# Attention and convolution mixer layer with top-4 routed experts and norms

A Trainium2 kernel in raw Bass, and a series of changes to it. Each change is traced through the code, then its result is given.

Weights stream in units through a ring: the sync queue loads `raw`, ScalarE makes the fp16 high part `whi`, VectorE and Pool share the low part `wlo`, and TensorE forms each product from three fp16 matmuls. After the mixer, a loop of `T + 3` steps pipelines eight token tiles: normalised rows are split and transposed through PSUM banks 4 and 5, the router picks four of 32 experts per token, and `place` computes slots for a table in device memory. `make_items` on VectorE and `count_items` on TensorE then turn the expert counts into work items of at most 256 rows. Each item gathers its rows, runs the up and down products with a clipped, sigmoid-gated activation, and scatter-adds into `y_rows`, which a final norm reads. Everything is ordered by hand-counted semaphores such as `dch`, whose waits in the items start from `DCH0 = 8`.

## The inputs

The reference program's inputs, by name, type and shape:

~~~text
x: float32 [1, 1024, 1024]
g_mix: float32 [1, 1024]
w_in: float32 [1, 1024, 1792]
b_in: float32 [1, 1792]
sinks: float32 [1, 8]
w_dw: float32 [1, 31, 512]
b_dw: float32 [1, 512]
ln_g: float32 [1, 512]
ln_b: float32 [1, 512]
g_attn_out: float32 [1, 512]
g_conv_out: float32 [1, 512]
w_out: float32 [1, 1024, 1024]
b_out: float32 [1, 1024]
g_ffn: float32 [1, 1024]
w_router: float32 [1, 1024, 32]
b_router: float32 [1, 32]
w1: float32 [1, 32, 1024, 2048]
b1: float32 [1, 32, 2048]
w2: float32 [1, 32, 1024, 1024]
b2: float32 [1, 32, 1024]
g_final: float32 [1024]
~~~

## The kernel

This version passes the check below. Parts that the changes do not touch are left out, as marked.

~~~python
import concourse.bass as bass
from concourse import mybir
from contextlib import ExitStack
F32 = mybir.dt.float32
F16 = mybir.dt.float16
BF16 = mybir.dt.bfloat16
U32 = mybir.dt.uint32
I32 = mybir.dt.int32
ALU = mybir.AluOpType
ACT = mybir.ActivationFunctionType
AXX = mybir.AxisListType.X
P = 128
SEQ = 1024
D = 1024
T = SEQ // P
KC = D // P
HEADS, KV, HD = 8, 2, 64
GROUP = HEADS // KV
CW = 512
CT = CW // P
TAPS = 31
NE, TOPK = 32, 4
HALF = 512
UNIT = KC * HALF
KV_UNIT = KC * 256
RING = 3
RAW_SLOT, RAW_BACK = (0, 1, 2, 3, 4, 2), (6, 6, 3, 6, 6, 3)
MIX_UNITS = 6
W1_UNITS, W2_UNITS = 4, 2
ITEM_UNITS = W1_UNITS + W2_UNITS
ITEM_ROWS = 256
WIDTHS = (64, 96, 128, 144, 160, 176, 192, 208, 224, 240, 256)
ITEMS = NE + SEQ * TOPK // ITEM_ROWS
EXTRA = ITEMS - NE
DVE_TOKENS = 704
PARTS = 3
GLU_EVERY = 22
XR = 6
FEW = 16
SPARE = ITEM_ROWS
DVE_SPLIT = 2560
W_SCALE, X_SCALE = 64.0, 16.0
Z_SCALE = W_SCALE * X_SCALE
LIMIT, ALPHA = 7.0, 1.702
EPS = 1e-5
SCORE_SCALE = HD ** -0.5
OUT_SCALE = X_SCALE * D ** 0.5
PARAMS = {}
# ... lines 49 to 53 left out
N_PARAMS = _at
CONSTS = {}
# ... lines 56 to 61 left out
N_CONSTS = _at
def hymba_layer_kernel(nc, x, w_units, w_kv, params, rows, b_v, b_router, w_router, b1, b2, consts, table0, zeros, out):
    h_rows = nc.dram_tensor("h_rows", (SEQ + SPARE, D), F32, kind="Internal").ap()
    y_rows = nc.dram_tensor("y_rows", (SEQ + SPARE, D), F32, kind="Internal").ap()
    table = nc.dram_tensor("slot_table", (NE * SEQ, 2), U32, kind="Internal").ap()
    ctx = ExitStack()
    with ctx:
        def sem(name):
            return ctx.enter_context(nc.semaphore(name))
        raw = ctx.enter_context(nc.sbuf_tensor("raw", [P, RING, UNIT], F32))
        whi = ctx.enter_context(nc.sbuf_tensor("whi", [P, RING, UNIT], F16))
        wlo = ctx.enter_context(nc.sbuf_tensor("wlo", [P, RING, UNIT], F16))
        KB = 256
        arena = ctx.enter_context(nc.sbuf_tensor("arena", [P, 111 * KB + 192], F32))
        ps = ctx.enter_context(nc.psum_tensor("ps", [P, 8, HALF], F32))
# ... lines 77 to 89 left out
        A, B, C, DD, G, E, K = 0, 32 * KB, 56 * KB, 65 * KB, 81 * KB, 93 * KB, 101 * KB
# ... lines 91 to 195 left out
        W_LAST = 3 * ITEMS
# ... lines 197 to 211 left out
        r_in, xr_in, xb_p, out_pe, x2_d, x2sq, rs2_p, h_d, hh_a, hl_d, tr_pe, hth, htl = (sem(n) for n in (
            "route_consts", "xr_loaded", "xb_done", "out_done", "x2_done", "x2_squared", "x2_rstd", "h_done", "h_hi_done", "h_lo_done", "h_transposed", "ht_hi_done", "ht_lo_done"))
        h_st, acc_st = [sem(f"h_stored{i}") for i in range(2)], [sem(f"acc_stored{i}") for i in range(XR)]
        xr_s = [sem(f"xr_loaded{i}") for i in range(XR)]
        rt_pe, ra, ea, gt_pe, rc, gb_pe, acc_d, scat = (sem(n) for n in (
            "router_done", "route_step", "gate_exp", "gates_transposed", "gates_t_copied", "gate_bias_done", "acc_done", "slots_stored"))
        rb = sem("slot_step")
        init = sem("tables_initialised")
        cnt_pe, it_d, st_pe, row_pe, items_ready = (sem(n) for n in ("counts_done", "item_step", "starts_done", "item_rows_done", "items_ready"))
        b1_in, b1_t, idx_in, lists_ready, clr = sem("b1_loaded"), sem("b1_tables"), sem("lists_loaded"), sem("lists_ready"), sem("expert_cleared")
        used, xt_ready, xt_hd, t_done = (sem(n) for n in ("units_used", "xt_ready", "xt_hi_done", "rows_transposed"))
        ig, is_, xg_in = sem("idx_gather"), sem("idx_scatter"), [sem("rows_gathered0"), sem("rows_gathered1")]
        dch, sig_a, ahi_a, yd, ysc = sem("dve_expert_step"), sem("sigmoid_done"), sem("act_hi_done"), sem("y_done"), [sem("y_scattered0"), sem("y_scattered1")]
        f_in = [sem(f"final_loaded{i}") for i in range(T)]
        gf_in, f_sq, f_rs, f_d, f_st = (sem(n) for n in ("g_final_loaded", "final_squared", "final_rstd", "final_done", "final_stored"))
        block = ctx.enter_context(nc.Block())
        def unit_cols(u):
            return KV_UNIT if u == 3 else UNIT
        def proj_reader(n):
            if n < 16:
                c, r = n // 4, n % 4
                return (ev_a, 2 * c + r + 1) if r < 2 else (ev_d, 2 * c + r - 1)
            return (ev_a, 8 + n - 15) if n < 26 else (ev_d, 8 + n - 25)
        def wait_mix_unit_used(e, u):
            e.wait_ge(*((proj, (8, 16, 24, 28)[u]) if u < 4 else (out_pe, 2 * T)))
        def wait_split(e, u):
            e.wait_ge(lo_dve, u + 1)
            e.wait_ge(lo_pool, u + 1)
        def chunks_of(bank):
            return ps[:, bank, :].bitcast(F16).rearrange("p (k c) -> p k c", c=P)
        def split_hi(e, src, slot, n):
            e.activation(whi[:, slot, 0:n], src[:, 0:n], ACT.Copy, scale=W_SCALE).then_inc(hi_done, 1)
# ... lines 244 to 250 left out
        def split_lo(e, src, slot, a, b, done):
            e.scalar_tensor_tensor(out=wlo[:, slot, a:b], in0=src[:, a:b], scalar=W_SCALE,
                                   in1=whi[:, slot, a:b], op0=ALU.mult, op1=ALU.subtract).then_inc(done, 1)
        def mixer_split(e, u):
            slot, n = u % RING, unit_cols(u)
            if u >= RING:
                wait_mix_unit_used(e, u - RING)
            if e is act_engine[0]:
                e.wait_ge(raw_full[slot], 16 * (u // RING + 1))
                split_hi(e, raw_slots[slot], slot, n)
            else:
                e.wait_ge(hi_done, u + 1)
                cut = DVE_SPLIT * n // UNIT
                if e is dve_engine[0]:
                    split_lo(e, raw_slots[slot], slot, 0, cut, lo_dve)
                else:
                    split_lo_pool(e, u + 1, raw_slots[slot], slot, cut, n)
        act_engine, dve_engine, pool_engine = [None], [None], [None]
        def all_stored(e, slots):
            for s, done in enumerate(slots):
                e.wait_ge(done, 16 * len(range(s, T, len(slots))))
        def after_waits(e):
            e.sem_inc(step_pool if e is pool_engine[0] else step_dve, 1)
        def item_hi(e, i, v):
            e.wait_ge(used, i * ITEM_UNITS + (v - 2))
# ... lines 276 to 281 left out
        def item_lo_dve(e, i, v):
            e.wait_ge(hi_done, i * ITEM_UNITS + (MIX_UNITS + v + 1))
            split_lo(e, raw_slots[RAW_SLOT[v % ITEM_UNITS]], v % RING, 0, DVE_SPLIT, lo_dve)
        def item_lo_pool(e, i, v):
            e.wait_ge(hi_done, i * ITEM_UNITS + (MIX_UNITS + v + 1))
            after_waits(e)
            split_lo_pool(e, i * ITEM_UNITS + (MIX_UNITS + v + 1), raw_slots[RAW_SLOT[v % ITEM_UNITS]], v % RING, DVE_SPLIT, UNIT)
        DCH0 = 8
        CLIPPED, MADE, SPLIT = (4, 11, 19, 27), (7, 15, 23, 31), (12, 20, 28, 32)
        items_flat = items.rearrange("p a b -> p (a b)")
        N_CONST_DMAS = 16 * 4
        @block.sync
        def _(e):
# ... lines 295 to 315 left out
            load_unit(2)
            e.dma_start(table, table0).then_inc(init, 16)
            e.dma_start(h_rows[SEQ:SEQ + SPARE, :], zeros).then_inc(init, 16)
            e.dma_start(y_rows[SEQ:SEQ + SPARE, :], zeros).then_inc(init, 16)
            for u in range(3, 8):
                load_unit(u)
# ... lines 322 to 324 left out
            def load_residual(t):
                if t >= XR:
                    e.wait_ge(acc_st[t % XR], 16 * (t // XR))
                e.dma_start(xr[:, t % XR, :], x[t * P:(t + 1) * P, :]).then_inc(xr_s[t % XR], 16)
            load_residual(0)
            load_residual(1)
            e.wait_ge(ms_pe, 4)
            e.dma_start(b2_sb[0:NE, :], b2).then_inc(r_in, 16)
            e.dma_start(wr, w_router).then_inc(r_in, 16)
            e.wait_ge(mhi_a, 4 * CT)
            e.wait_ge(mlo_p, 4 * CT)
            e.dma_start(b1_sb.rearrange("p a b -> p (a b)"), b1).then_inc(b1_in, 16)
            def first_item(v):
                if RAW_SLOT[v] < RING:
                    for s in (hi_done, lo_dve, lo_pool):
                        e.wait_ge(s, MIX_UNITS + v + 1 - RAW_BACK[v])
                e.dma_start(raw_slots[RAW_SLOT[v]], w_units[MIX_UNITS - 1 + v]).then_inc(raw_full[RAW_SLOT[v]], 16)
            for t in range(T + 3):
                if t + 2 < T:
                    load_residual(t + 2)
                if 1 <= t <= T:
                    e.wait_ge(hl_d, t)
                    e.dma_start(h_rows[(t - 1) * P:t * P, :], h_pair_f[:, (t - 1) % 2, :]).then_inc(h_st[(t - 1) % 2], 16)
                if t == T + 2:
                    e.wait_ge(scat, 16 * TOPK * T)
                    src = table.rearrange("(x s p) w -> p x s w", p=P, s=SEQ // P)
                    for blk in range(2):
                        e.dma_start(idx_all[:, 0:NE, blk, :], src[:, :, blk, :]).then_inc(idx_in, 16)
                    e.wait_ge(items_ready, 1)
                    last_item = e.value_load(items_flat[0:1, W_LAST:W_LAST + 1], min_val=NE - 1, max_val=ITEMS - 1)
                    with e.If(last_item > NE - 1):
                        for k in range(NE, ITEMS):
                            row = e.value_load(items_flat[0:1, ITEMS + k:ITEMS + k + 1], min_val=0, max_val=(NE - 1) * SEQ + 3 * ITEM_ROWS)
                            src = table[bass.ds(row, ITEM_ROWS), :].rearrange("(b p) w -> p b w", p=P)
                            e.dma_start(idx_all[:, k, :, :], src).then_inc(idx_in, 16)
                        e.wait_ge(idx_in, 32 + 16 * EXTRA)
                        e.sem_inc(lists_ready, 1)
                    with e.Else():
                        e.wait_ge(idx_in, 32)
                        e.sem_inc(lists_ready, 1)
                if t == T:
                    first_item(2)
                if t == T + 1:
                    for s in range(2, XR):
                        e.wait_ge(acc_st[s], 16)
                    first_item(3)
                if t >= 3:
                    e.wait_ge(acc_d, 2 * (t - 2))
                    e.dma_start(y_rows[(t - 3) * P:(t - 2) * P, :], xr[:, (t - 3) % XR, :]).then_inc(acc_st[(t - 3) % XR], 16)
            def item_weights(i, expert, first=0):
                for v in range(first, ITEM_UNITS):
                    for s in (hi_done, lo_dve, lo_pool):
                        e.wait_ge(s, i * ITEM_UNITS + (MIX_UNITS + v + 1 - RAW_BACK[v]))
                    src = w_units[bass.ds(expert * ITEM_UNITS + (MIX_UNITS - 1 + v), 1)].rearrange("a p n -> p (a n)")
                    e.dma_start(raw_slots[RAW_SLOT[v]], src).then_inc(raw_full[RAW_SLOT[v]], 16)
            e.wait_ge(gb_pe, 2 * T)
            e.wait_ge(hl_d, T)
            e.wait_ge(rt_pe, T)
            for blk in range(2):
                e.wait_ge(xg_in[blk], 16)
            first_item(4)
            first_item(5)
            with e.Fori(1, NE) as i:
                item_weights(i, i)
            e.wait_ge(items_ready, 1)
            last_item = e.value_load(items_flat[0:1, W_LAST:W_LAST + 1], min_val=NE - 1, max_val=ITEMS - 1)
            with e.If(last_item > NE - 1):
                with e.Fori(NE, last_item + 1) as i:
                    expert = e.value_load(items_flat[0:1, bass.ds(i, 1)], min_val=0, max_val=NE - 1)
                    item_weights(i, expert)
            e.nop()
            for s in (hi_done, lo_dve, lo_pool):
                e.wait_ge(s, last_item * ITEM_UNITS + (MIX_UNITS + ITEM_UNITS))
            e.dma_start(g_final, rows[3]).then_inc(gf_in, 16)
            e.wait_ge(ysc[0], last_item * 16 + 32)
            e.wait_ge(ysc[1], last_item * 16 + 32)
            for t in range(T):
                e.dma_start(fin[:, t, :], y_rows[t * P:(t + 1) * P, :]).then_inc(f_in[t], 16)
            for t in range(T):
                e.wait_ge(f_d, t + 1)
                e.dma_start(out[t * P:(t + 1) * P, :], fin[:, t, :]).then_inc(f_st, 16)
            e.wait_ge(f_st, 16 * T)
        @block.tensor
        def _(e):
            def product(out_ap, l_hi, l_lo, r_hi, r_lo, start, stop):
                e.matmul(out_ap, l_hi, r_hi, start=start, stop=False)
                e.matmul(out_ap, l_hi, r_lo, start=False, stop=False)
                return e.matmul(out_ap, l_lo, r_hi, start=False, stop=stop)
            e.wait_ge(id_in, 16)
# ... lines 414 to 449 left out
            def channel_mean(bank, src, done):
                for j in range(CT):
                    last = e.matmul(ps[:, bank, :], mean_w, src[:, j, :], start=(j == 0), stop=(j == CT - 1))
                last.then_inc(done, 1)
# ... lines 454 to 501 left out
            def branch_meansq(i):
                e.wait_ge(csq_a, CT * (i + 1))
                e.wait_ge(*((ve_d, 1) if i == 0 else (mse_d, i)))
                channel_mean(7, sq, ms_pe)
# ... lines 506 to 528 left out
            def parts_t(row_pair, bank):
# ... lines 530 to 533 left out
                return last
            def h_t(t):
                e.wait_ge(hl_d, t + 1)
                if t == 0:
                    e.wait_ge(pta, 2 * T)
                    e.wait_ge(ptd, 2 * T)
                else:
                    e.wait_ge(htl, t)
                    e.wait_ge(hth, t)
                last = parts_t(h_pair[:, t % 2, :], 4)
                last.then_inc(tr_pe, 1)
            def router(t):
                e.wait_ge(htl, t + 1)
# ... lines 547 to 556 left out
            def positions(t):
                e.wait_ge(ra, 11 * (t + 1))
                for s in range(t):
                    e.matmul(ps[:, 6, NE:2 * NE], ones_b, mb[:, s, :], start=(s == 0), stop=False)
                e.matmul(ps[:, 6, NE:2 * NE], before_b, mb[:, t, :], start=(t == 0), stop=True)
                e.transpose(ps[0:NE, 6, P:2 * P], gates_g, cs["ident"]).then_inc(gt_pe, 1)
            def gate_bias(t, half):
                e.wait_ge(rc, t + 1)
                if t == 0 and half == 0:
                    e.wait_ge(mse_d, 4)
                elif half or t:
                    e.wait_ge(acc_d, 2 * t + half)
                if t == T - 1 and half == 0:
                    e.wait_ge(items_ready, 1)
                e.matmul(ps[:, 7, :], gt_sb[0:NE, :], b2_sb[0:NE, half * HALF:(half + 1) * HALF],
                         start=True, stop=True).then_inc(gb_pe, 1)
            def count_items():
                e.wait_ge(rc, T)
                e.wait_ge(acc_d, 2 * (T - 1))
                for t in range(T):
                    last = e.matmul(ps[0:NE, 6, 2 * P:2 * P + 1], mb[:, t, :], ones_b[:, 0:1], start=(t == 0), stop=(t == T - 1))
                last.then_inc(cnt_pe, 1)
                e.wait_ge(it_d, 4)
                e.matmul(ps[0:NE, 6, 2 * P + 2:2 * P + 3], cs["before"][0:NE, 0:NE], xe[0:NE, :], start=True, stop=True).then_inc(st_pe, 1)
                e.wait_ge(it_d, 18)
                e.matmul(ps[0:1, 7, 0:4 * ITEMS], cs["ones"][0:NE, 0:1], itm[0:NE, :, :].rearrange("p a b -> p (a b)"),
                         start=True, stop=True).then_inc(row_pe, 1)
            for t in range(T + 3):
                if t == T + 2:
                    count_items()
                if t < T:
                    out_half(t, 0)
                if t == 0:
                    branch_meansq(3)
                if t == 1:
                    e.wait_ge(r_in, 32)
                if 2 <= t <= T + 1:
                    positions(t - 2)
                if 3 <= t:
                    gate_bias(t - 3, 0)
                if 1 <= t <= T:
                    h_t(t - 1)
                if t < T:
                    out_half(t, 1)
                if 3 <= t:
                    gate_bias(t - 3, 1)
                if 1 <= t <= T:
                    router(t - 1)
            def rows_t(block, banks):
                return parts_t(xg_pair[:, block, :], banks)
            def transpose_rows(i, n):
                e.wait_ge(xg_in[0], i * 16 + 32)
                e.wait_ge(xg_in[1], i * 16 + 32)
                e.wait_ge(dch, i * 32 + (DCH0 + CLIPPED[2]))
                with e.If(n > P):
                    rows_t(1, 0)
                rows_t(0, 6).then_inc(t_done, 1)
            def up(u, width):
                slot, pair = u % RING, 2 * (u % 2)
                for tile in range(4):
                    for k in range(KC):
                        at = k * HALF + tile * P
                        last = product(ps[:, pair + tile // 2, (tile % 2) * ITEM_ROWS:(tile % 2) * ITEM_ROWS + width],
                                       whi[:, slot, at:at + P], wlo[:, slot, at:at + P],
                                       xt_hi[:, k, 0:width], xt_lo[:, k, 0:width], k == 0, k == KC - 1)
                last.then_inc(used, 1)
            def all_up(i, width):
                for u in range(W1_UNITS):
                    e.wait_ge(lo_dve, i * ITEM_UNITS + (MIX_UNITS + u + 1))
                    e.wait_ge(lo_pool, i * ITEM_UNITS + (MIX_UNITS + u + 1))
                    if u >= 2:
                        e.wait_ge(dch, i * 32 + (DCH0 + CLIPPED[u - 2]))
                    up(u, width)
            def by_width(n, widths, body):
# ... lines 631 to 633 left out
                mid = len(widths) // 2
                with e.If(n <= widths[mid - 1]):
                    by_width(n, widths[:mid], body)
                    e.nop()
                with e.Else():
                    by_width(n, widths[mid:], body)
                    e.nop()
            def down(half, blk, first, last_k):
                slot = (W1_UNITS + half) % RING
                for k in range(first, last_k):
                    at = k * HALF
                    toks = slice(blk * P, (blk + 1) * P)
                    last = product(ps[:, 4 + 2 * half + blk, :], act_hi[:, k, toks], act_lo[:, k, toks],
                                   whi[:, slot, at:at + HALF], wlo[:, slot, at:at + HALF], k == 0, k == KC - 1)
                return last
            def item(i, n_last):
                n = e.value_load(items_flat[0:1, bass.ds(i + 2 * ITEMS, 1)], min_val=0, max_val=ITEM_ROWS)
                e.wait_ge(xt_ready, i + 1)
                by_width(n, WIDTHS, lambda w: all_up(i, w))
                if not n_last:
                    n_next = e.value_load(items_flat[0:1, bass.ds(i + (2 * ITEMS + 1), 1)], min_val=0, max_val=ITEM_ROWS)
                    transpose_rows(i, n_next)
                for half in range(W2_UNITS):
                    e.wait_ge(lo_dve, i * ITEM_UNITS + (MIX_UNITS + W1_UNITS + half + 1))
                    e.wait_ge(lo_pool, i * ITEM_UNITS + (MIX_UNITS + W1_UNITS + half + 1))
                    if half == 0:
                        e.wait_ge(dch, i * 32 + (DCH0 + SPLIT[2]))
                    elif not n_last:
                        e.wait_ge(xt_ready, i + 2)
                    with e.If(n > P):
                        down(half, 1, 0, KC - 2)
                    down(half, 0, 0, KC - 2)
                    if half == 0:
                        e.wait_ge(dch, i * 32 + (DCH0 + SPLIT[3]))
                    with e.If(n > P):
                        down(half, 1, KC - 2, KC)
                    down(half, 0, KC - 2, KC).then_inc(used, 1)
            e.wait_ge(items_ready, 1)
            last_item = e.value_load(items_flat[0:1, W_LAST:W_LAST + 1], min_val=NE - 1, max_val=ITEMS - 1)
            e.wait_ge(xg_in[0], 16)
            e.wait_ge(xg_in[1], 16)
            e.wait_ge(dch, DCH0)
            rows_t(1, 0)
            rows_t(0, 4).then_inc(t_done, 1)
            with e.Fori(0, last_item) as i:
                item(i, False)
            item(last_item, True)
        @block.scalar
        def _(e):
# ... lines 683 to 697 left out
            def tap_products(ms):
                for m in ms:
# ... lines 700 to 704 left out
                    if m >= PARTS:
                        before = products[m - PARTS]
                        e.wait_ge(tap_p, before[0] * TAPS + before[1] + 1)
                    e.activation(tap_part[:, m % PARTS, :], cu[c][:, DVE_TOKENS + k:SEQ + k], ACT.Copy,
                                 scale=par["w_dw"][:, c * TAPS + k:c * TAPS + k + 1]).then_inc(tap_m, 1)
            for n in range(26):
# ... lines 711 to 752 left out
            def root(h, k):
                e.wait_ge(*((ve_d, k) if k <= 2 else (mse_d, k - 2)))
                e.activation(rs[:, h, :], rs[:, h, :], ACT.Sqrt).then_inc(root_a, 1)
# ... lines 756 to 762 left out
            def swish_squares(h):
                for j in range(CT):
                    e.wait_ge(s_d, CT * h + j + 1)
                    e.activation(sq[:, j, :], conv[:, j, h * HALF:(h + 1) * HALF], ACT.Square).then_inc(csq_a, 1)
            def head_squares(h):
                e.wait_ge(og_a, 8 * (h + 1))
                e.wait_ge(ms_pe, 2 + h)
                for j in range(CT):
                    e.activation(sq[:, j, :], heads[h][:, j, :], ACT.Square).then_inc(csq_a, 1)
# ... lines 772 to 814 left out
            def h_hi(t):
                e.wait_ge(tr_pe, t + 1)
                if t:
                    e.wait_ge(rt_pe, t)
                e.activation(ht_hi, chunks_of(4), ACT.Copy).then_inc(hth, 1)
            for t in range(T + 1):
# ... lines 821 to 830 left out
                if t < T:
                    e.wait_ge(h_d, t + 1)
                    if t >= 2:
                        e.wait_ge(tr_pe, t - 1)
                        e.wait_ge(h_st[t % 2], 16 * (t // 2))
                    e.activation(h_pair[:, t % 2, 0:D], h_sb, ACT.Copy).then_inc(hh_a, 1)
            mixer_split(e, 7)
            mixer_split(e, 8)
            def rows_hi(i):
                e.wait_ge(t_done, i + 1)
                e.activation(xt_hi[:, :, 0:P], chunks_of(6), ACT.Copy).then_inc(xt_hd, 1)
            def sigmoid(i, u):
                e.wait_ge(dch, i * 32 + (DCH0 + CLIPPED[u]))
                e.activation(sig, glu, ACT.Sigmoid, scale=ALPHA / Z_SCALE).then_inc(sig_a, 1)
            def act_high(i, u):
                e.wait_ge(dch, i * 32 + (DCH0 + MADE[u]))
                e.activation(act_hi[:, 2 * u:2 * u + 2, :], act, ACT.Copy).then_inc(ahi_a, 1)
            def item(i, n_last):
                for u in range(3):
# ... lines 850 to 854 left out
                if not n_last:
                    rows_hi(i + 1)
                    for v in (6, 7, 8):
                        item_hi(e, i, v)
            e.wait_ge(items_ready, 1)
            last_item = e.value_load(items_flat[0:1, W_LAST:W_LAST + 1], min_val=NE - 1, max_val=ITEMS - 1)
            e.wait_ge(t_done, 1)
# ... lines 862 to 871 left out
        def _(e):
# ... lines 873 to 875 left out
            def u_lo_part(t):
                e.wait_ge(u_hd, t + 1)
                src = ps[:, 2 * (t % 2):2 * (t % 2) + 2, :].rearrange("p a (k c) -> p (a k) c", c=P)
                e.tensor_tensor(u_lo[:, :, t * P:(t + 1) * P], src, u_hi[:, :, t * P:(t + 1) * P], ALU.subtract).then_inc(u_ld, 1)
# ... lines 880 to 929 left out
            def centre(h):
                e.wait_ge(mean_pe, h + 1)
                for j in range(CT):
                    c = conv[:, j, h * HALF:(h + 1) * HALF]
                    e.tensor_tensor(c, c, ps[:, 7 - h, :], ALU.subtract).then_inc(sub_d, 1)
# ... lines 935 to 947 left out
            def plus_eps(src_done, k, bank, h, done):
                e.wait_ge(src_done, k)
                e.tensor_scalar(rs[:, h, :], ps[:, bank, :], EPS, None, ALU.add).then_inc(done, 1)
            def inverse(h, k):
                e.wait_ge(root_a, k)
                e.reciprocal(rs[:, h, :], rs[:, h, :]).then_inc(rstd_d, 1)
                e.wait_ge(rstd_d, k)
            def ln_scale(h):
                for j in range(CT):
                    c = conv[:, j, h * HALF:(h + 1) * HALF]
                    e.tensor_tensor(c, c, rs[:, h, :], ALU.mult).then_inc(y_d, 1)
            def swish_product(h):
                for j in range(CT):
                    c = conv[:, j, h * HALF:(h + 1) * HALF]
                    e.wait_ge(z_p, CT * h + j + 1)
                    e.tensor_tensor(c, c, sq[:, j, :], ALU.mult).then_inc(s_d, 1)
            def branch_eps(i):
                plus_eps(ms_pe, i + 1, 7, i % 2, mse_d)
# ... lines 966 to 1020 left out
            def normed(t):
                e.wait_ge(rs2_p, t + 1)
                e.scalar_tensor_tensor(out=h_sb, in0=xr[:, t % XR, :], scalar=rs2[:, t:t + 1], in1=g_ffn,
                                       op0=ALU.mult, op1=ALU.mult).then_inc(h_d, 1)
            def h_low(t):
                e.wait_ge(tr_pe, t + 1)
                if t:
                    e.wait_ge(rt_pe, t)
                e.tensor_copy(ht_lo, chunks_of(5)).then_inc(htl, 1)
            def h_parts_low(t):
                e.wait_ge(hh_a, t + 1)
                pair = h_pair[:, t % 2, :]
                e.tensor_tensor(pair[:, D:2 * D], h_sb, pair[:, 0:D], ALU.subtract).then_inc(hl_d, 1)
            def route(t):
                k = 11 * t
                def step(ins, n):
                    ins.then_inc(ra, 1)
                    e.wait_ge(ra, k + n)
# ... lines 1039 to 1044 left out
                step(e.tensor_tensor(oh[:, t % 2, :, :], cs["iota"].unsqueeze(1).to_broadcast([P, TOPK, NE]),
                                     ixf.unsqueeze(2).to_broadcast([P, TOPK, NE]), ALU.is_equal), 6)
                with nc.allow_low_precision(reason="zeros and ones"):
                    step(e.tensor_reduce(mb[:, t, :], oh[:, t % 2, :, :].rearrange("p k e -> p e k"), AXX, ALU.add), 7)
            def route_gates(t):
                k = 11 * t
                def step(ins, n):
                    ins.then_inc(ra, 1)
                    e.wait_ge(ra, k + n)
# ... lines 1054 to 1060 left out
                step(e.tensor_reduce(gates_g, gk.rearrange("p k e -> p e k"), AXX, ALU.add), 11)
            def place(t):
                def step(ins, n):
                    ins.then_inc(rb, 1)
                    e.wait_ge(rb, 4 * t + n)
                e.wait_ge(gt_pe, t + 1)
                step(e.tensor_tensor(posb, ps[:, 6, NE:2 * NE], cs["base"], ALU.add), 1)
                step(e.tensor_tensor(gk, oh[:, t % 2, :, :], posb.unsqueeze(1).to_broadcast([P, TOPK, NE]), ALU.mult), 2)
                step(e.tensor_reduce(slf, gk, AXX, ALU.add), 3)
                step(e.tensor_copy(slots[:, t, :], slf), 4)
                if t:
                    e.wait_ge(gb_pe, 2 * t)
                e.tensor_copy(gt_sb[0:NE, :], ps[0:NE, 6, P:2 * P]).then_inc(rc, 1)
            def add_bias(t, half):
                e.wait_ge(gb_pe, 2 * t + half + 1)
                c = xr[:, t % XR, half * HALF:(half + 1) * HALF]
                e.tensor_tensor(c, c, ps[:, 7, :], ALU.add).then_inc(acc_d, 1)
            e.wait_ge(b1_t, 1)
            def make_items():
                def step(ins, n):
                    ins.then_inc(it_d, 1)
                    e.wait_ge(it_d, n)
                q = slice(0, NE)
                e.wait_ge(cnt_pe, 1)
                step(e.tensor_copy(cnt[q], ps[q, 6, 2 * P:2 * P + 1]), 1)
                step(e.tensor_scalar(xe[q], cnt[q], float(ITEM_ROWS), None, ALU.is_gt), 2)
                step(e.scalar_tensor_tensor(out=xe[q], in0=cnt[q], scalar=2.0 * ITEM_ROWS, in1=xe[q], op0=ALU.is_gt, op1=ALU.add), 3)
                step(e.scalar_tensor_tensor(out=xe[q], in0=cnt[q], scalar=3.0 * ITEM_ROWS, in1=xe[q], op0=ALU.is_gt, op1=ALU.add), 4)
                e.wait_ge(st_pe, 1)
                step(e.tensor_copy(st[q], ps[q, 6, 2 * P + 2:2 * P + 3]), 5)
                step(e.tensor_tensor(en[q], st[q], xe[q], ALU.add), 6)
                step(e.tensor_scalar(mt[q], cs["extra"][q], st[q], None, ALU.is_ge), 7)
                step(e.scalar_tensor_tensor(out=mt[q], in0=cs["extra"][q], scalar=en[q], in1=mt[q], op0=ALU.is_lt, op1=ALU.mult), 8)
                step(e.tensor_scalar(rr[q], cs["extra"][q], st[q], 1.0, ALU.subtract, ALU.add), 9)
                step(e.tensor_scalar(itm[q, 0, NE:ITEMS], mt[q], cs["e"][q], None, ALU.mult), 10)
                step(e.tensor_copy(itm[q, 0, 0:NE], cs["item_e"][q, 0:NE]), 11)
                step(e.tensor_scalar(t1[q], rr[q], float(ITEM_ROWS), cs["e_row"][q], ALU.mult, ALU.add), 12)
                step(e.tensor_tensor(itm[q, 1, NE:ITEMS], t1[q], mt[q], ALU.mult), 13)
                step(e.tensor_copy(itm[q, 1, 0:NE], cs["item_row"][q, 0:NE]), 14)
                step(e.tensor_scalar(t1[q], rr[q], -float(ITEM_ROWS), cnt[q], ALU.mult, ALU.add), 15)
                step(e.tensor_tensor(itm[q, 2, NE:ITEMS], t1[q], mt[q], ALU.mult), 16)
                step(e.tensor_scalar(itm[q, 2, 0:NE], cs["eye"][q], cnt[q], None, ALU.mult), 17)
                step(e.tensor_scalar(itm[q, 3, :], cs["item_e"][q], 0.0, xe[q], ALU.mult, ALU.add), 18)
                e.wait_ge(row_pe, 1)
                row = ps[0:1, 7, 0:4 * ITEMS]
                step(e.tensor_copy(items_flat[0:1, 0:2 * ITEMS], row[:, 0:2 * ITEMS]), 19)
                step(e.tensor_scalar(items_flat[0:1, 2 * ITEMS:3 * ITEMS], row[:, 2 * ITEMS:3 * ITEMS], float(ITEM_ROWS), None, ALU.min), 20)
                e.tensor_scalar(items_flat[0:1, 3 * ITEMS:4 * ITEMS], row[:, 3 * ITEMS:4 * ITEMS], float(NE - 1), None, ALU.add).then_inc(items_ready, 1)
            for t in range(T + 3):
                if t == T + 2:
                    make_items()
                    e.wait_ge(tr_pe, T)
                    all_stored(e, h_st)
                    for a in (act_lo, y_sb, glu, lin, act):
                        e.memset(a, 0.0).then_inc(dch, 1)
                if 3 <= t:
                    add_bias(t - 3, 0)
                if 1 <= t <= T:
                    h_low(t - 1)
                if 2 <= t <= T + 1:
                    place(t - 2)
                if 3 <= t:
                    add_bias(t - 3, 1)
                if t < T:
                    residual(t)
                if 1 <= t <= T:
                    route(t - 1)
                if t < T:
                    normed(t)
                if 1 <= t <= T:
                    route_gates(t - 1)
                if t < T:
                    h_parts_low(t)
                if t == T:
                    for a in (xt_hi, xt_lo, act_hi):
                        e.memset(a, 0.0).then_inc(dch, 1)
            mixer_split(e, 7)
            e.wait_ge(dch, DCH0)
            def rows_low(i, n, first=False):
                e.wait_ge(t_done, i + 1)
                if first:
                    e.tensor_copy(xt_hi[:, :, P:2 * P], chunks_of(0))
                    e.tensor_copy(xt_lo[:, :, P:2 * P], chunks_of(1))
                else:
                    after_waits(e)
                    with e.If(n > P):
                        e.tensor_copy(xt_hi[:, :, P:2 * P], chunks_of(0))
                        e.tensor_copy(xt_lo[:, :, P:2 * P], chunks_of(1))
                e.wait_ge(xt_hd, i + 1)
                e.tensor_copy(xt_lo[:, :, 0:P], chunks_of(5 if first else 7)).then_inc(xt_ready, 1)
            def clip(i, u, expert, w):
                e.wait_ge(used, i * ITEM_UNITS + (u + 1))
                e.wait_ge(dch, i * 32 + (DCH0 + (MADE[u - 1] if u else 0)))
                for p in range(2):
                    bank, j = 2 * (u % 2) + p, 2 * u + p
                    e.tensor_scalar(glu[:, p, 0:w], ps[:, bank, 0:w], g_top[:, j, bass.ds(expert, 1)],
                                    g_add[:, j, bass.ds(expert, 1)], ALU.min, ALU.add).then_inc(dch, 1)
                    e.tensor_scalar(lin[:, p, 0:w], ps[:, bank, ITEM_ROWS:ITEM_ROWS + w], l_top[:, j, bass.ds(expert, 1)],
                                    l_low[:, j, bass.ds(expert, 1)], ALU.min, ALU.max).then_inc(dch, 1)
            def make(i, u, expert, w):
                e.wait_ge(sig_a, i * 4 + (u + 1))
                e.scalar_tensor_tensor(out=gs[:, :, 0:w], in0=glu[:, :, 0:w], scalar=X_SCALE / Z_SCALE ** 2, in1=sig[:, :, 0:w],
                                       op0=ALU.mult, op1=ALU.mult).then_inc(dch, 1)
                e.wait_ge(dch, i * 32 + (DCH0 + MADE[u] - 2))
                for p in range(2):
                    e.scalar_tensor_tensor(out=act[:, p, 0:w], in0=lin[:, p, 0:w], scalar=l_add[:, 2 * u + p, bass.ds(expert, 1)],
                                           in1=gs[:, p, 0:w], op0=ALU.add, op1=ALU.mult).then_inc(dch, 1)
            def act_low(i, u, w):
                e.wait_ge(ahi_a, i * 4 + (u + 1))
                e.tensor_tensor(act_lo[:, 2 * u:2 * u + 2, 0:w], act[:, :, 0:w], act_hi[:, 2 * u:2 * u + 2, 0:w],
                                ALU.subtract).then_inc(dch, 1)
            def output(i, half, w):
                e.wait_ge(used, i * ITEM_UNITS + (W1_UNITS + half + 1))
                if half == 0:
                    e.wait_ge(ysc[0], i * 16 + 16)
                    e.wait_ge(ysc[1], i * 16 + 16)
                gate = [idx_all[:, bass.ds(i, 1), blk, 1].bitcast(F32) for blk in range(2)]
                for blk in reversed(range(w // P)):
                    last = e.tensor_scalar(y_sb[:, blk, half * HALF:(half + 1) * HALF], ps[:, 4 + 2 * half + blk, :], gate[blk],
                                           1.0 / Z_SCALE, ALU.mult, ALU.mult)
                last.then_inc(yd, 1)
# ... lines 1182 to 1201 left out
            def item(i, n_last):
                n = e.value_load(items_flat[0:1, bass.ds(i + 2 * ITEMS, 1)], min_val=0, max_val=ITEM_ROWS)
                expert = e.value_load(items_flat[0:1, bass.ds(i, 1)], min_val=0, max_val=NE - 1)
                n_next = None
                if not n_last:
                    n_next = e.value_load(items_flat[0:1, bass.ds(i + (2 * ITEMS + 1), 1)], min_val=0, max_val=ITEM_ROWS)
                with e.If(n > P):
                    item_of_width(i, expert, ITEM_ROWS, n_next)
                with e.Else():
                    item_of_width(i, expert, P, n_next)
            e.wait_ge(items_ready, 1)
            last_item = e.value_load(items_flat[0:1, W_LAST:W_LAST + 1], min_val=NE - 1, max_val=ITEMS - 1)
            rows_low(0, None, first=True)
            e.wait_ge(lists_ready, 1)
            with e.Fori(0, last_item) as i:
                item(i, False)
            item(last_item, True)
            e.wait_ge(gf_in, 16)
            for t in range(T):
# ... lines 1221 to 1224 left out
        def _(e):
# ... lines 1226 to 1229 left out
            def rstd(dst, src, k):
                e.tensor_scalar(dst, src, D * EPS, 0.0, ALU.add, ALU.add).then_inc(eps_p, 1)
                e.wait_ge(eps_p, k)
                return e.tensor_tensor(dst, dst, cs["power"], ALU.pow)
# ... lines 1234 to 1250 left out
            e.tensor_scalar(mean_w, cs["ones"], 1.0 / CW, 0.0, ALU.mult, ALU.add).then_inc(setup, 1)
            tap_sums = conv[:, :, DVE_TOKENS:SEQ]
            for c in range(CT):
                e.wait_ge(ev_d, 2 * c + 2)
# ... lines 1255 to 1257 left out
                for k in range(TAPS):
                    src, w = cu[c][:, DVE_TOKENS + k:SEQ + k], par["w_dw"][:, c * TAPS + k:c * TAPS + k + 1]
                    if k == 0:
                        e.tensor_scalar(tap_sums[:, c, :], src, w, par["b_dw"][:, c:c + 1], ALU.mult, ALU.add).then_inc(tap_p, 1)
# ... lines 1262 to 1269 left out
            def affine(h):
                for j in range(CT):
                    c = conv[:, j, h * HALF:(h + 1) * HALF]
                    e.wait_ge(sgm_a, CT * h + j + 1)
                    e.tensor_scalar(c, c, par["ln_g"][:, j:j + 1], par["ln_b"][:, j:j + 1], ALU.mult, ALU.add).then_inc(z_p, 1)
# ... lines 1275 to 1294 left out
            def residual_bias(t):
                e.wait_ge(xr_s[t % XR], 16 * (t // XR + 1))
                c = xr[:, t % XR, :]
                e.tensor_tensor(c, c, b_out, ALU.add).then_inc(xb_p, 1)
# ... lines 1299 to 1333 left out
            mixer_split(e, 7)
            e.wait_ge(items_ready, 1)
            last_item = e.value_load(items_flat[0:1, W_LAST:W_LAST + 1], min_val=NE - 1, max_val=ITEMS - 1)
            e.wait_ge(lists_ready, 1)
            def gather(blk, rows=P):
                e.indirect_dma_start(xg[0:rows, blk, :], None, h_rows, bass.IndirectOffsetOnAxis(ap=idx_g[0:rows, blk, 0:1], axis=0)).then_inc(xg_in[blk], 16)
            def scatter(blk, rows=P):
                e.indirect_dma_start(y_rows, bass.IndirectOffsetOnAxis(ap=idx_s[0:rows, blk, 0:1], axis=0), y_sb[0:rows, blk, :], None,
                                     compute_op=ALU.add).then_inc(ysc[blk], 16)
            def fetch_rows(k, n=None):
                e.tensor_copy(idx_g.rearrange("p a b -> p (a b)"), idx_all[:, bass.ds(k, 1), :, :].rearrange("p a b w -> p (a b w)")).then_inc(ig, 1)
                e.wait_ge(ig, k + 1)
                after_waits(e)
# ... lines 1347 to 1354 left out
            def scatter_rows(i, n, k):
                e.wait_ge(ysc[0], k)
                e.wait_ge(ysc[1], k)
                after_waits(e)
                e.tensor_copy(idx_s.rearrange("p a b -> p (a b)"), idx_all[:, bass.ds(i, 1), :, :].rearrange("p a b w -> p (a b w)")).then_inc(is_, 1)
                e.wait_ge(is_, i + 2)
                e.wait_ge(yd, i * 2 + 2)
# ... lines 1362 to 1380 left out
            all_stored(e, acc_st)
            e.tensor_copy(idx_s.rearrange("p a b -> p (a b)"), idx_all[:, 0, :, :].rearrange("p b w -> p (b w)")).then_inc(is_, 1)
            e.wait_ge(is_, 1)
            e.wait_ge(dch, DCH0)
            scatter(0, FEW)
            scatter(1, FEW)
# ... lines 1387 to 1394 left out
def _constants(np):
    c = np.zeros((P, N_CONSTS), np.float32)
    def put(name, a):
        lo, hi = CONSTS[name]
        c[:a.shape[0], lo:hi] = a
# ... lines 1400 to 1405 left out
    put("iota", np.tile(np.arange(NE), (P, 1)))
    put("base", np.tile(np.arange(NE) * SEQ, (P, 1)))
# ... lines 1408 to 1414 left out
    put("extra", np.tile(np.arange(EXTRA), (P, 1)))
# ... lines 1416 to 1421 left out
def kernel(**inputs):
# ... lines 1423 to 1428 left out
    def chunks(w):
        return w.reshape(w.shape[0] // P, P, w.shape[1]).transpose(1, 0, 2)
# ... lines 1431 to 1441 left out
    def cols(v):
        return v.reshape(-1, P).T
# ... lines 1444 to 1462 left out
    args = [nc.dram_tensor(k, v.shape, mybir.dt.from_np(v.dtype), kind="ExternalInput").ap() for k, v in arrays.items()]
    out = nc.dram_tensor("out", (SEQ, D), F32, kind="ExternalOutput").ap()
# ... lines 1465 to 1468 left out
~~~

## The check

Each version is built for the chip and then run in the instruction-level simulator with its race detector on. The run must end, and the outputs must be finite and agree with the reference within bounds. A version can fail by a data race (a PSUM bank conflict among them), a semaphore race, a deadlock, NaN or inf, wrong values, a read of memory that it has not written, or a refusal by the build. The simulator fills memory that was never written with NaN and refuses most reads of bytes that still belong to an earlier tile.

## Change 1, to the kernel above

This one passes the check and is taken as given; some later changes start from it.

~~~diff
--- before.py
+++ after.py
@@ -380,9 +380,19 @@
             e.wait_ge(gb_pe, 2 * T)
             e.wait_ge(hl_d, T)
             e.wait_ge(rt_pe, T)
-            for blk in range(2):
-                e.wait_ge(xg_in[blk], 16)
             first_item(4)
+            e.wait_ge(items_ready, 1)
+            last_item = e.value_load(items_flat[0:1, W_LAST:W_LAST + 1], min_val=NE - 1, max_val=ITEMS - 1)
+            with e.If(last_item > NE - 1):
+                for k in range(NE, ITEMS):
+                    row = e.value_load(items_flat[0:1, ITEMS + k:ITEMS + k + 1], min_val=0, max_val=(NE - 1) * SEQ + 3 * ITEM_ROWS)
+                    src = table[bass.ds(row, ITEM_ROWS), :].rearrange("(b p) w -> p b w", p=P)
+                    e.dma_start(idx_all[:, k, :, :], src).then_inc(idx_in, 16)
+                e.wait_ge(idx_in, 32 + 16 * EXTRA)
+                e.sem_inc(lists_ready, 1)
+            with e.Else():
+                e.wait_ge(idx_in, 32)
+                e.sem_inc(lists_ready, 1)
             first_item(5)
             with e.Fori(1, NE) as i:
                 item_weights(i, i)
@@ -1109,10 +1119,6 @@
             for t in range(T + 3):
                 if t == T + 2:
                     make_items()
-                    e.wait_ge(tr_pe, T)
-                    all_stored(e, h_st)
-                    for a in (act_lo, y_sb, glu, lin, act):
-                        e.memset(a, 0.0).then_inc(dch, 1)
                 if 3 <= t:
                     add_bias(t - 3, 0)
                 if 1 <= t <= T:
@@ -1133,6 +1139,11 @@
                     h_parts_low(t)
                 if t == T:
                     for a in (xt_hi, xt_lo, act_hi):
+                        e.memset(a, 0.0).then_inc(dch, 1)
+                if t == T + 1:
+                    e.wait_ge(tr_pe, T)
+                    all_stored(e, h_st)
+                    for a in (act_lo, y_sb, glu, lin, act):
                         e.memset(a, 0.0).then_inc(dch, 1)
             mixer_split(e, 7)
             e.wait_ge(dch, DCH0)
~~~

## Change 2, on top of change 1

~~~diff
--- before.py
+++ after.py
@@ -350,18 +350,6 @@
                     src = table.rearrange("(x s p) w -> p x s w", p=P, s=SEQ // P)
                     for blk in range(2):
                         e.dma_start(idx_all[:, 0:NE, blk, :], src[:, :, blk, :]).then_inc(idx_in, 16)
-                    e.wait_ge(items_ready, 1)
-                    last_item = e.value_load(items_flat[0:1, W_LAST:W_LAST + 1], min_val=NE - 1, max_val=ITEMS - 1)
-                    with e.If(last_item > NE - 1):
-                        for k in range(NE, ITEMS):
-                            row = e.value_load(items_flat[0:1, ITEMS + k:ITEMS + k + 1], min_val=0, max_val=(NE - 1) * SEQ + 3 * ITEM_ROWS)
-                            src = table[bass.ds(row, ITEM_ROWS), :].rearrange("(b p) w -> p b w", p=P)
-                            e.dma_start(idx_all[:, k, :, :], src).then_inc(idx_in, 16)
-                        e.wait_ge(idx_in, 32 + 16 * EXTRA)
-                        e.sem_inc(lists_ready, 1)
-                    with e.Else():
-                        e.wait_ge(idx_in, 32)
-                        e.sem_inc(lists_ready, 1)
                 if t == T:
                     first_item(2)
                 if t == T + 1:
~~~

The change deletes the list load at t == T + 2 of the sync loop, leaving the one between first_item(4) and first_item(5). Two things are to be checked: whether the waits on gb_pe, hl_d and rt_pe ahead of the remaining load can be met while lists_ready is still zero, and whether lists_ready rises only after idx_in has counted every DMA into idx_all.

Ahead of the remaining load, sync waits for `acc_d` at 16, `gb_pe` at 16, `hl_d` at 8 and `rt_pe` at 8. `h_parts_low(7)` and `router(7)` give the last two at t = 7 and t = 8. `gate_bias(7, 0)` needs `rc` 8, `acc_d` 14 and `items_ready`; `gate_bias(7, 1)` needs `acc_d` 15 from `add_bias(7, 0)`. VectorE waits for `lists_ready` only after its loop, and TensorE waits for `xg_in` only after its own. All four counts are met while `lists_ready` is zero. `first_item(4)` adds no wait, since `RAW_SLOT[4]` is 4, above `RING`, and `acc_d` at 16 still puts it behind `make_items()`.

The two DMAs at `T + 2` add 32 to `idx_in`. The `If` arm issues `EXTRA` = 16 more, 256 counts, and waits for 288; the `Else` arm issues none and waits for 32. Each target is the whole sum issued, so all data has landed. One arm runs, so `lists_ready` rises once, to the 1 that Pool and VectorE wait for.

Verdict: it passes the check.

Result: the version passed the check.

## Change 3, on top of change 1

~~~diff
--- before.py
+++ after.py
@@ -600,6 +600,8 @@
                     branch_meansq(3)
                 if t == 1:
                     e.wait_ge(r_in, 32)
+                if 1 <= t <= T:
+                    h_t(t - 1)
                 if 2 <= t <= T + 1:
                     positions(t - 2)
                 if 3 <= t:
@@ -1119,6 +1121,10 @@
             for t in range(T + 3):
                 if t == T + 2:
                     make_items()
+                    e.wait_ge(tr_pe, T)
+                    all_stored(e, h_st)
+                    for a in (act_lo, y_sb, glu, lin, act):
+                        e.memset(a, 0.0).then_inc(dch, 1)
                 if 3 <= t:
                     add_bias(t - 3, 0)
                 if 1 <= t <= T:
@@ -1139,11 +1145,6 @@
                     h_parts_low(t)
                 if t == T:
                     for a in (xt_hi, xt_lo, act_hi):
-                        e.memset(a, 0.0).then_inc(dch, 1)
-                if t == T + 1:
-                    e.wait_ge(tr_pe, T)
-                    all_stored(e, h_st)
-                    for a in (act_lo, y_sb, glu, lin, act):
                         e.memset(a, 0.0).then_inc(dch, 1)
             mixer_split(e, 7)
             e.wait_ge(dch, DCH0)
~~~

The change adds a call of h_t(t - 1) before positions in the tensor loop, keeping the later call, and moves five vector memsets from T + 1 to T + 2. Two things are to be checked: whether each tr_pe count that is waited for stands for the matching tile's finished transposes, and whether every write of PSUM banks 4 and 5 is ordered against the reads in h_hi and h_low.

At t = 1 TensorE calls `h_t(0)` twice, and each call ends in `last.then_inc(tr_pe, 1)`. Tile 0 alone takes `tr_pe` to 2, yet `h_low(1)` at t = 2 waits for 2 as the sign of tile 1. Sixteen increments serve eight tiles, so the counts no longer name their tile.

`parts_t(h_pair[:, t % 2, :], 4)` fills the banks that `h_hi` reads as `chunks_of(4)` and `h_low` as `chunks_of(5)`. The first call lifts `tr_pe` to 1 and releases `h_low(0)`. The second call takes the `t == 0` branch: `hl_d` at 1, `pta` and `ptd` at `2 * T`, all met already. `htl` and `hth` are waited for only in the `else` branch. TensorE rewrites bank 5 while VectorE's `tensor_copy` reads it, and this comes before the false count at t = 2. Writing equal data does not help: the Trainium skill's PSUM page makes such a pair in one bank and quadrant a hardware collision. The moved memsets keep the count of `dch`, since 3 + 5 still gives `DCH0`.

Verdict: it fails with a data race.

Result: the version failed with a data race.

~~~text
PsumBankConflict: PSUM bank conflict (core 0): DVE READ(ps) and the earlier PE WRITE(ps) both use PSUM bank 5, partitions 0-31, and nothing orders them: the earlier instruction is PE instruction #1294 and engine DVE is only synchronized with PE instructions through #1278. Two engines may not access one 2048-byte PSUM bank within the same 32-partition quadrant at the same time, reads included and whether or not their bytes overlap (here partitions 0-127 on PE and 0-127 on DVE): the bank is one single-ported RAM per partition and the hardware does not arbitrate. On trn2 the NEFF runs to completion and NRT reports TRAINIUM_NC_ERROR_TYPE_PSUM_COLLISION (NRT_EXEC_COMPLETED_WITH_ERR, code 1004), a colliding read can return corrupted data and a colliding Activation or DVE write is mostly dropped; measured for every pairing of a PE write, an Activation read or write and a DVE read or write in one block, clean across quadrants and across banks. Order the two with a semaphore wait, or put them on different banks. (neuron-cc's scheduler fences such pairs, in a pass concourse does not run; Tile serializes the accesses to each PSUM bank.)
[cut]
~~~

## Change 4, on top of change 2

~~~diff
--- before.py
+++ after.py
@@ -1107,6 +1107,10 @@
             for t in range(T + 3):
                 if t == T + 2:
                     make_items()
+                    e.wait_ge(tr_pe, T)
+                    all_stored(e, h_st)
+                    for a in (act_lo, y_sb, glu, lin, act):
+                        e.memset(a, 0.0).then_inc(dch, 1)
                 if 3 <= t:
                     add_bias(t - 3, 0)
                 if 1 <= t <= T:
@@ -1127,11 +1131,6 @@
                     h_parts_low(t)
                 if t == T:
                     for a in (xt_hi, xt_lo, act_hi):
-                        e.memset(a, 0.0).then_inc(dch, 1)
-                if t == T + 1:
-                    e.wait_ge(tr_pe, T)
-                    all_stored(e, h_st)
-                    for a in (act_lo, y_sb, glu, lin, act):
                         e.memset(a, 0.0).then_inc(dch, 1)
             mixer_split(e, 7)
             e.wait_ge(dch, DCH0)
~~~

The change moves the waits on tr_pe and h_st and the five memsets of act_lo, y_sb, glu, lin and act from the end of T + 1 to T + 2, after make_items. Two things are to be checked: whether dch can reach DCH0 with no cycle among the waits, and whether the bytes of those five buffers hold nothing still in use when the memsets run.

`dch` gains 3 at `t == T` and 5 at `t == T + 2`: exactly `DCH0`. The memsets wait for `tr_pe` at 8 and `h_st` at 64 per slot. `h_t(7)` precedes `count_items()` on TensorE, whose `cnt_pe` `make_items()` has already seen. The last `h_rows` store, at sync's t = 8, needs `hl_d` at 8 and `acc_d` at 10, both from VectorE's t = 7. TensorE's wait for `acc_d` at 15 is served after the memsets, which do not need it. There is no circle.

`tr_pe` and `h_st` close the reads of `h_pair`. Live buffers such as `gt_sb` and `b2_sb` already outlast the memsets in the version it starts from. TensorE's reads of the `make_items()` tables end with `st_pe` and `row_pe`. `items_flat`, `raw_slots[3]` and `idx_all` serve the same items as the five buffers, so they are separate bytes. `first_item(4)` and `lists_ready` follow `acc_d` at 16, raised by `add_bias(7, 1)` behind the memsets on VectorE's FIFO queue. Pool's scatters read `y_sb` after `dch` reaches 8.

Verdict: it passes the check.

Result: the version passed the check.
